# A change to a kernel

A Trainium2 kernel in raw Bass. Each change is traced through the code before it is run; then its result is given, and at the end why.

## The inputs

From the reference program:

~~~python
D_MODEL = 2048
BATCH = 1
SEQ = 256
DEPTH = 1
N_BRANCH = 4
MIX_W = D_MODEL // 4
POOL_GROUPS = 4
POOL_WINDOWS = (2, 4, 8, 16)
POOL_GC = MIX_W // POOL_GROUPS
POOL_OUT = D_MODEL // POOL_GROUPS
CONF_W = MIX_W
CONF_KERNEL = 31
SC_W = MIX_W
SC_KERNEL = 3
FN_GROUPS = 4
FN_GC = MIX_W // FN_GROUPS
OFF_A = 0
OFF_B = OFF_A + MIX_W
OFF_C = OFF_B + 2 * CONF_W
OFF_D = OFF_C + 3 * SC_W
OFF_G = OFF_D + MIX_W
N_IN = OFF_G + N_BRANCH * D_MODEL
N_GROUPS = 4
EXPERTS_PER_GROUP = 8
N_EXPERTS = N_GROUPS * EXPERTS_PER_GROUP
TOP_K = 2
D_EXPERT = D_MODEL // 4
EXPERT_BLOCK = 128
EPS = 1e-6
kernel_name = "hybrid_pool_conformer_shortconv_fnet_hmoe_adaln"
_drawn_inputs = setup_inputs
def setup_inputs(seed: int = 0) -> dict:
    key = jax.random.key(seed)
    ks = iter(jax.random.split(key, 32))
    L, D = DEPTH, D_MODEL
    def nrm(shape, scale):
        return jax.random.normal(next(ks), shape, jnp.float32) * scale
    return {
        "x": nrm((BATCH, SEQ, D), 1.0),
        "c": nrm((BATCH, D), 1.0),
        "ada_w": nrm((L, D, 6 * D), 0.5 * D ** -0.5),
        "ada_b": nrm((L, 6 * D), 0.01),
        "norm1_g": 1.0 + nrm((L, D), 0.02),
        "w_in": nrm((L, D, N_IN), D ** -0.5),
        "pool_w": nrm((L, POOL_GROUPS, POOL_GC, POOL_OUT), POOL_GC ** -0.5),
        "pool_scale": 1.0 + nrm((L, D), 0.02),
        "conf_dw_w": nrm((L, CONF_KERNEL, CONF_W), CONF_KERNEL ** -0.5),
        "conf_dw_b": nrm((L, CONF_W), 0.01),
        "conf_ln_g": 1.0 + nrm((L, CONF_W), 0.02),
        "conf_ln_b": nrm((L, CONF_W), 0.01),
        "conf_w_out": nrm((L, CONF_W, D), CONF_W ** -0.5),
        "sc_conv_w": nrm((L, SC_KERNEL, SC_W), SC_KERNEL ** -0.5),
        "sc_w_out": nrm((L, SC_W, D), SC_W ** -0.5),
        "fnet_w_out": nrm((L, MIX_W, D), MIX_W ** -0.5),
        "w_o": nrm((L, D, D), D ** -0.5),
        "norm2_g": 1.0 + nrm((L, D), 0.02),
        "rg_w": nrm((L, D, N_GROUPS), D ** -0.5),
        "rg_b": nrm((L, N_GROUPS), 0.01),
        "re_w": nrm((L, D, N_EXPERTS), D ** -0.5),
        "re_b": nrm((L, N_EXPERTS), 0.01),
        "exp_w1": nrm((L, N_EXPERTS, D, D_EXPERT), D ** -0.5),
        "exp_w3": nrm((L, N_EXPERTS, D, D_EXPERT), D ** -0.5),
        "exp_w2": nrm((L, N_EXPERTS, D_EXPERT, D), D_EXPERT ** -0.5),
        "final_g": 1.0 + nrm((D,), 0.02),
    }
def setup_inputs(seed=0):
    import zlib
    import numpy as np
    out = dict(_drawn_inputs(seed))
    spreads = {}
    factors = {'pool_scale': 16.62,
     'conf_dw_b': 8.0,
     'conf_ln_g': 21.099,
     'conf_ln_b': 34.809,
     'rg_b': 22.033,
     're_b': 30.777,
     'final_g': 7.459,
     'norm2_g': 4.314}
    for name, (base, spread) in spreads.items():
        noise = np.random.default_rng([zlib.crc32(name.encode()), seed]).standard_normal(out[name].shape)
        drawn = base * np.exp(spread * noise) if base else spread * noise
        out[name] = __import__('jax').numpy.asarray(drawn.astype(out[name].dtype))
    for name, factor in factors.items():
        out[name] = (out[name] * factor).astype(out[name].dtype)
    return out
~~~

## The kernel

This version passes the check below. Parts that the changes do not touch are left out, as marked.

~~~python
from contextlib import ExitStack
import concourse.bass as bass
from concourse import mybir
F32 = mybir.dt.float32
F32R = mybir.dt.float32r
BF16 = mybir.dt.bfloat16
I32 = mybir.dt.int32
ALU = mybir.AluOpType
ACT = mybir.ActivationFunctionType
AX_X = mybir.AxisListType.X
P = 128
D = 2048
S = 256
KT = D // P
TT = S // P
MIX = D // 4
MT = MIX // P
N_BRANCH = 4
# ... lines 19 to 26 left out
SLOT = 4096
N_SLOT = 7
W_SLOTS = 4
BW = 4
ADA = 5
H_HI = 6
AHEAD = 3
GATE_PIECES = KT // 2
ADA_FIRST = 4
NWIN = 64
# ... lines 37 to 46 left out
C_PS, C_DWB, C_LNG, C_LNB, C_SCW = 128, 144, 148, 152, 156
C_DW = 168
N_COL = C_DW + CONF_K * MT
# ... lines 50 to 54 left out
def build(nc, x, c, ada_w, ada_b, norm1_g, w_in, pool_w, pool_scale, conf_dw_w, conf_dw_b, conf_ln_g,
          conf_ln_b, branch_w, sc_conv_w, w_o, norm2_g, rg_w, rg_b, re_w, re_b, exp_w1, exp_w3,
          exp_w2, final_g, keep_consts, mix_consts, iota_const, out):
    with ExitStack() as ctx:
        def sb(name, shape, dt=F32):
            return ctx.enter_context(nc.sbuf_tensor(name, shape, dt))
        def sem(name):
            return ctx.enter_context(nc.semaphore(name))
# ... lines 63 to 65 left out
        r_b = sb("r_b", [P, KT * S])
        r_m = sb("r_m", [P, 4096 + 2048 + 2176 + 2048])
        r_c = sb("r_c", [P, N_MIXC])
        keep = sb("keep", [P, N_KEEP])
        col = sb("col", [P, N_COL])
        mod = sb("mod", [P, 6, KT])
        scale1 = sb("scale1", [P, KT])
        scale2 = sb("scale2", [P, KT])
        ccol = sb("ccol", [P, KT])
        stat = sb("stat", [P, 32])
        def slot(s):
            return ring[:, s, :]
        hT = r_h[:, :].rearrange("p (c t) -> p c t", c=KT)
# ... lines 79 to 87 stand in the diff
        o = 6144 + MT * (S + CONF_K - 1)
        cxpad = r_m[:, o:o + MT * (S + SC_K - 1)].rearrange("p (c t) -> p c t", c=MT)
        pq = r_m[:, 6144:6144 + 2048].rearrange("p (q n) -> p q n", q=4)
        diag = r_m[:, 8320:8320 + 2048].rearrange("p (c k) -> p c k", c=KT)
        acc = r_m[:, 8320:8320 + 2048]
        iota = r_m[:, 8320:8320 + 512]
        YS = r_m[:, 0:KT * PADDED].rearrange("p (c j) -> p c j", c=KT)
        e0 = KT * PADDED
        rw = r_m[:, e0:e0 + KT * 36].rearrange("p (c n) -> p c n", c=KT)
        silu_sb = r_m[:, e0 + 576:e0 + 832]
        logitT = r_m[0:36, e0 + 576:e0 + 832]
# ... lines 99 to 105 left out
        h_hi = at("h_hi", [P, KT, S], F32R, H_HI * SLOT * 4)
        h_lo = at("h_lo", [P, KT, S], F32R, N_SLOT * SLOT * 4)
# ... lines 108 to 110 left out
        m_hi_a, m_hi_b = (at(f"m_hi_{i}", [P, KT // 2, S], F32R, i * SLOT * 4) for i in (5, 6))
        m_lo = at("m_lo", [P, KT, S], F32R, 147456)
# ... lines 113 to 118 left out
        xparts = at("xparts", [P, 3, TT, D], BF16, 90112)
# ... lines 120 to 124 left out
        h_sb = [r_m[:, e0:e0 + 512], r_c[:, 2688:3200]]
        selw = r_b[:, 1024:3072]
        fgrow = r_b[:, 2048:4096]
        squares = r_b[:, 0:2048]
        remain = r_b
        ii = keep[:, K_II:K_II + 64]
        ident, ones, tri = keep[:, 0:128], keep[:, 128:256], keep[:, 256:384]
# ... lines 132 to 148 left out
        ps = ctx.enter_context(nc.psum_tensor("ps", [P, 8, 512], F32))
        def tiles(b, n=2):
            return ps[:, b:b + n, :].rearrange("p b (h t) -> p (b h) t", t=S)
# ... lines 152 to 156 left out
        ada_tile = [sem(f"ada_tile{i}") for i in range(2)]
        w_in_sem = [sem(f"w_in_sem{i}") for i in range(W_SLOTS)]
        w_used = sem("w_used")
        h_split = sem("h_split")
        h_parts = sem("h_parts")
        g_hi_done = sem("g_hi_done")
        g_lo_done = sem("g_lo_done")
# ... lines 164 to 169 stand in the diff
        xn_ready = sem("xn_ready")
        xT_done = sem("xT_done")
        xT_saved = sem("xT_saved")
        summed = sem("summed")
        mod_ready = sem("mod_ready")
        h_ready = sem("h_ready")
        unit_saved = sem("unit_saved")
        y_done = sem("y_done")
        y_saved = sem("y_saved")
# ... lines 179 to 192 left out
        row_done = sem("row_done")
        row_saved = sem("row_saved")
# ... lines 195 to 260 left out
        UNIT_COLS = [OFF_B + MIX, OFF_B, OFF_C + MIX, OFF_C + 2 * MIX, OFF_C, OFF_D, OFF_A]
        N_UNIT = len(UNIT_COLS)
# ... lines 263 to 265 left out
        UNITS = N_UNIT + 16
        def u_bank(n):
            return 4 * (n % 2)
        def y_bank(n):
            return 4 * (n % 2) + 2
        block = ctx.enter_context(nc.Block())
        @block.sync
        def _(sp):
            def load_ada(v, k, s, done):
                sp.dma_start(slot(s).rearrange("p (k n) -> p k n", k=2),
                             ada_v[:, 2 * k:2 * k + 2, bass.ds(v * D, D)]).then_inc(done, 16)
            def load_w(q, half, first):
                sp.dma_start(slot(q % W_SLOTS).rearrange("p (k n) -> p k n", k=8),
                             win_v[:, 8 * half:8 * half + 8, bass.ds(first, MIX)]
# ... lines 280 to 298 left out
            def gate_w(g, x):
                q = G0 + x
                if isinstance(g, int) and x < W_SLOTS and g == 0:
                    sp.wait_ge(w_used, q - W_SLOTS + 1)
                else:
                    sp.wait_ge(g_used, 4 * (x - W_SLOTS + 1) + 32 * g)
                load_w(q, x % 2, OFF_G + x // 2 * MIX + g * D)
            def ada_tiles(vec, k, n, used):
                for i in range(n):
                    sp.wait_ge(acc_step, used + k + i - 1)
                    sp.dma_start(slot(ADA)[:, i % 2 * D:(i % 2 + 1) * D], ada_v[:, k + i, vec * D:(vec + 1) * D]
                                 ).then_inc(ada_tile[i % 2], 16)
            gate_w(0, 0)
            load_ada_more(13)
            load_ada_more(14)
            gate_w(0, 1)
            load_ada_more(15)
            for j in range(4):
                gate_w(0, 2 * j + 2)
                ada_tiles(SC2, 4 * j, 2, 64)
# ... lines 319 to 324 stand in the diff
                for j in range(4):
                    for x in (2 * j + 2, 2 * j + 3):
                        if x < 8 or not last:
                            gate_w(g, x)
                    if not last:
                        for i in range(2):
                            sp.wait_ge(acc_step, 80 + 2 * j + i - 1 + 8 * (g - 1))
                            sp.dma_start(slot(ADA)[:, i * D:(i + 1) * D],
                                         ada_kp[bass.ds((g - 1) * 8 + 2 * j + i, 1), :, GT2 * D:(GT2 + 1) * D]
                                         .rearrange("k p n -> (k p) n")).then_inc(ada_tile[i], 16)
                    if j % 2 == 0:
                        sp.wait_ge(y_done, 4 * g + j)
                        sp.dma_start(slot(BW).rearrange("p (k n) -> p k n", k=4),
                                     br_v[bass.ds(g - 1, 1), :, :, j * MIX:(j + 2) * MIX]
                                     .rearrange("b p k n -> (b p) k n")).then_inc(bw_in, 16)
            with sp.Fori(1, N_BRANCH - 1) as g:
                branch_loads(g, False)
            branch_loads(N_BRANCH - 1, True)
            for n in range(8):
                if n == 2:
# ... lines 345 to 351 stand in the diff
                if n < W_SLOTS:
                    sp.wait_ge(g_used, 4 * (32 + n - W_SLOTS + 1))
                else:
                    sp.wait_ge(g_used, 128 + 4 * (n - W_SLOTS + 1))
                sp.dma_start(slot((WO0 + n) % W_SLOTS).rearrange("p (k n) -> p k n", k=2),
                             wo_v[:, 2 * n:2 * n + 2, :]).then_inc(w_in_sem[(WO0 + n) % W_SLOTS], 16)
            def load_w13(e, c):
                for m, w in enumerate((e1_v, e3_v)):
                    sp.dma_start(chunk(c % 4)[:, m * 1024:(m + 1) * 1024].rearrange("p (k n) -> p k n", k=2),
                                 w[bass.ds(e, 1), :, 2 * c:2 * c + 2, :].rearrange("e p k n -> (e p) k n")
                                 ).then_inc(w13_in[c % 4], 16)
            def load_w2(e, q):
                sp.dma_start(chunk(4 + q).rearrange("p (f n) -> p f n", f=FT),
                             e2_v[bass.ds(e, 1), :, :, q * MIX:(q + 1) * MIX].rearrange("e p f n -> (e p) f n")
                             ).then_inc(w2_in[q], 16)
            for s in (2, 3, 0, 1):
                if s == 1:
                    sp.wait_ge(wo_done, 8)
                else:
                    sp.wait_ge(g_used, 128 + 4 * (5 + (s - 2) % 4))
# ... lines 372 to 381 left out
            with sp.Fori(1, MAXPASS) as p:
                with sp.If(p < n_pass):
                    before = sp.value_load(etab[0:1, bass.ds(p - 1, 1)], min_val=0, max_val=NE - 1)
                    e = sp.value_load(etab[0:1, bass.ds(p, 1)], min_val=0, max_val=NE - 1)
# ... lines 386 to 392 left out
            last_e = sp.value_load(etab[0:1, bass.ds(n_pass - 1, 1)], min_val=0, max_val=NE - 1)
# ... lines 394 to 397 left out
            sp.dma_start(fgrow, final_g.rearrange("(o d) -> o d", o=1).broadcast_to([P, D])).then_inc(fg_in, 16)
            for t in range(TT):
                sp.wait_ge(fin_ready, t + 1)
                sp.dma_start(out_v[:, t, :], slot(2)[:, t * D:(t + 1) * D]).then_inc(out_done, 16)
# ... lines 402 to 414 left out
        def _(pe):
            mm = nc.tensor.matmul
# ... lines 417 to 421 left out
            nc.tensor.transpose(ps[:, 7, 320:336], crow, ident[0:KT, 0:KT]).then_inc(cols_t, 1)
# ... lines 423 to 454 left out
            def unit_N(n, loaded):
                for half in range(2):
                    q = (2 * n + half) % W_SLOTS
                    pe.wait_ge(w_in_sem[q], loaded)
                    w = slot(q).rearrange("p (k n) -> p k n", k=8)
                    for kk in range(8):
                        k = 8 * half + kk
                        for t in range(TT):
                            last = mm(ps[:, u_bank(n) + t, :], hT[:, k, t * P:(t + 1) * P], w[:, kk, :],
# ... lines 464 to 466 left out
            for n in range(5):
                if n >= 2:
                    pe.wait_ge(unit_saved, n - 1)
                unit_T(n, 16 * (n // 2 + 1))
                if n == 3:
                    pe.wait_ge(conv_done, 1)
                    for m in range(MT):
                        last = mm(ps[:, y_bank(n), 0:S], ones, brT[:, 1, m, :], start=(m == 0), stop=(m == MT - 1))
                    last.then_inc(ln_sum, 1)
                if n == 4:
                    pe.wait_ge(ln_step, 1)
                    pe.wait_ge(sc_done, 1)
                    for m in range(MT):
                        last = mm(ps[:, y_bank(n), 0:S], ones, pq[:, m, 0:S], start=(m == 0), stop=(m == MT - 1))
                    last.then_inc(ln_sum, 1)
            sum_ada(2, 3)
            for n in (5, 6):
                pe.wait_ge(unit_saved, n - 1)
                unit_N(n, 16 * (n // 2 + 1))
            pe.wait_ge(unit_saved, 6)
# ... lines 487 to 489 left out
            for q in range(4):
                b = (2, 3, 6, 7)[q]
                for t in range(TT):
                    last = mm(ps[:, b, :], tmp[0][:, t * MIX + q * P:t * MIX + (q + 1) * P], dftp[:, t, :],
                              start=(t == 0), stop=(t == TT - 1))
                last.then_inc(dft_done, 1)
            pe.wait_ge(unit_saved, 7)
            pt = tiles(0)
            for q in range(4):
                for t in range(TT):
                    last = mm(pt[:, q, :], tmp[1][:, t * MIX + q * P:t * MIX + (q + 1) * P], pool_c[:, t, q, :],
# ... lines 501 to 510 stand in the diff
                mm(tiles(2)[:, q, :], dftc[:, 0:128], pq[:, q, 0:S], start=True, stop=False)
# ... lines 512 to 534 stand in the diff
            for j in range(4):
                n = N_UNIT + j
                if j == 1:
                    pe.wait_ge(pool_ready, 1)
                elif j >= 2:
# ... lines 540 to 546 stand in the diff
                if j >= 2:
# ... lines 548 to 581 stand in the diff
            for k in range(KT):
                last = mm(ps[:, 6, k:k + 1], acc[:, k * P:(k + 1) * P], ones[:, 0:1], start=True, stop=True)
# ... lines 584 to 589 stand in the diff
                hi = g_hi[y % 4][:, (n % 2) * MIX:(n % 2 + 1) * MIX]
                o = (y % 4) * 1024 + (n % 2) * MIX
                lo = g_lo[:, (WO0 + y // 4) % W_SLOTS, o:o + MIX]
                m_hi = (m_hi_a, m_hi_b)[k // 8][:, k % 8, t * P:(t + 1) * P]
# ... lines 594 to 609 stand in the diff
                for n in range(4):
                    for k in (14, 15):
                        last = wo_products(k, t, n)
                    last.then_inc(wo_done, 1)
            pe.wait_ge(x1_ready, 8)
            for t in range(TT):
                pe.wait_ge(xn2_ready, t + 1)
            for b in range(8):
                for k in (2 * b, 2 * b + 1):
                    for t in range(TT):
                        last = nc.tensor.transpose(tiles(b, 1)[:, k % 2, t * P:(t + 1) * P],
                                                   xn2[:, t, k * P:(k + 1) * P], ident)
                last.then_inc(h2_t, 1)
            pe.wait_ge(iota_in, 48)
            for k in range(KT):
                if k % 2 == 0:
                    pe.wait_ge((h2_ready, h2_readyV)[k // 2 % 2], 2 * (k // 4) + 2)
                mm(ps[0:36, 0, 0:S], rw[:, k, :], h2T[:, k, :], start=(k == 0), stop=False)
            mm(ps[0:36, 0, 0:S], lrow[0:1, :], ones[0:1, :].unsqueeze(1).broadcast_to([1, TT, P]), start=False,
               stop=True).then_inc(logit_done, 1)
            pe.wait_ge(logit_saved, 1)
            for t in range(TT):
                last = nc.tensor.transpose(ps[:, 1, t * 36:(t + 1) * 36], logitT[:, t * P:(t + 1) * P],
                                           ident[0:36, 0:36])
# ... lines 634 to 636 left out
            mm(ps[:, 1, 0:32], tri, mall[:, 0, :], start=True, stop=True)
            mm(ps[:, 1, 32:64], ones, mall[:, 0, :], start=True, stop=False)
            mm(ps[:, 1, 32:64], tri, mall[:, 1, :], start=False, stop=True)
            mm(ps[0:32, 2, 0:P], mall[:, 0, :], ones, start=True, stop=False)
            mm(ps[0:32, 2, 0:P], mall[:, 1, :], ones, start=False, stop=True).then_inc(pos_done, 1)
            pe.wait_ge(cnt_ready, 1)
            mm(ps[:, 3, 0:32], ct[:, 0, :], tri[0:32, 0:32], start=True, stop=True)
            mm(ps[0:32, 3, 32:33], tri[0:32, 0:32], ct[:, 0, 0:1], start=True, stop=True)
            mm(ps[0:32, 3, 33:34], tri[0:32, 0:32], ct[:, 1, 0:1], start=True, stop=True).then_inc(start_done, 1)
            pe.wait_ge(pass_hot, 1)
            mm(ps[0:1, 2, 0:MAXPASS], keep[0:32, K_IDX:K_IDX + 1], eh[:, 0, :], start=True, stop=True)
            mm(ps[0:1, 2, 64:64 + MAXPASS], ones[0:32, 0:1], eh[:, 1, :], start=True, stop=True)
            mm(ps[0:1, 2, 128:129], ones[0:32, 0:1], ct[:, 1, 0:1], start=True, stop=True).then_inc(pass_done, 1)
            gat = ps[:, 0, :].rearrange("p (c n) -> p c n", n=NWIN)
            ye = ps[:, 4:8, :].rearrange("p b (c n) -> p (b c) n", n=P)
            def gather(half):
                for kk in range(HALF):
# ... lines 654 to 741 left out
        def _(act):
# ... lines 743 to 766 left out
            for t in range(TT):
                A(x_in[:, t, :], x_in[:, t, :], ACT.Copy, scale=stat[:, 2 + t:3 + t]).then_inc(xn_ready, 1)
            for b in range(8):
                act.wait_ge(xT_done, b + 1)
                A(r_h[:, b * 512:(b + 1) * 512], ps[:, b, :], ACT.Copy).then_inc(xT_saved, 1)
# ... lines 772 to 778 left out
            A(tmp[0], ps[:, 0:2, :], ACT.Sigmoid).then_inc(unit_saved, 1)
            act.wait_ge(w_used, 2 * (3))
            act.wait_ge(unit_saved, 2)
            A(tmp[0], ps[:, 0:2, :], ACT.Copy).then_inc(unit_saved, 1)
            act.wait_ge(conv_done, 2)
            act.wait_ge(sc_done, 1)
            A(pq[:, :, 0:S], brT[:, 1, :, :], ACT.Square).then_inc(ln_step, 1)
            act.wait_ge(inv_ready, 2)
            A(tmp[1][:, 0:S], tmp[1][:, 0:S], ACT.Sqrt).then_inc(root_done, 1)
            act.wait_ge(conv_done, 3)
            for m in range(MT):
                A(brT[:, 1, m, :], brT[:, 1, m, :], ACT.Silu, bias=col[:, C_LNB + m:C_LNB + m + 1],
                  scale=col[:, C_LNG + m:C_LNG + m + 1]).then_inc(conf_ready, 1)
            act.wait_ge(w_used, 2 * (6))
            act.wait_ge(unit_saved, 5)
            A(tmp[0], ps[:, 4:6, :], ACT.Copy).then_inc(unit_saved, 1)
            act.wait_ge(w_used, 2 * (7))
            A(tmp[1], ps[:, 0:2, :], ACT.Copy).then_inc(unit_saved, 1)
            act.wait_ge(acc_step, 64)
            A(h_hi[:, :, :], hT, ACT.Copy).then_inc(h_split, 1)
            for q in range(4):
                act.wait_ge(dft_done, q + 1)
                act.wait_ge(ln_sum, 2)
                A(pq[:, q, :], ps[:, (2, 3, 6, 7)[q], :], ACT.Copy).then_inc(dft_saved, 1)
            act.wait_ge(pool_done, 1)
            A(r_b[:, 0:1024], ps[:, 0:2, :], ACT.Copy).then_inc(pool_ready, 1)
            act.wait_ge(dft_done, 5)
            A(r_b[:, 3072:4096], ps[:, 2:4, :], ACT.Copy).then_inc(dft_saved, 1)
            def gate(g, last):
                for j in range(4):
                    for x in range(8 * j + AHEAD, 8 * j + 8 + AHEAD):
                        if x < 32 or not last:
                            gate_high(g, x)
# ... lines 812 to 823 stand in the diff
                    act.wait_ge(w_in_sem[q % W_SLOTS], 16 * (q // W_SLOTS + 1) + 32 * g)
                if not (isinstance(g, int) and 32 * g + x < 4):
                    act.wait_ge(g_used, x - 3 + 32 * g)
                A(g_hi[x % 4], slot(q % W_SLOTS)[:, (x % 4) * 1024:(x % 4 + 1) * 1024], ACT.Copy
                  ).then_inc(g_hi_done, 1)
            def wo_high(y):
                q = WO0 + y // 4
                if y % 4 == 0:
                    act.wait_ge(w_in_sem[q % W_SLOTS], 16 * (q // W_SLOTS + 1))
                act.wait_ge(g_used, 128 + y - 3)
# ... lines 834 to 841 stand in the diff
            gate(0, False)
# ... lines 843 to 853 stand in the diff
                act.wait_ge(x1_ready, 4 * t + 4)
                A(xn2[:, t, :], x1[:, t, :], ACT.Square, accum_out=stat[:, 4 + t:5 + t]).then_inc(sq_done, 1)
            for t in range(TT):
                r = stat[:, 6 + t:7 + t]
                act.wait_ge(inv_ready, 3 + t)
                A(r, r, ACT.Sqrt).then_inc(root_done, 1)
                act.wait_ge(root_done, 3 + t)
                A(xn2[:, t, :], x1[:, t, :], ACT.Copy, scale=stat[:, 6 + t:7 + t]).then_inc(xn2_ready, 1)
            act.wait_ge(xn2_ready, 2)
            act.wait_ge(x1_ready, 8)
            A(xparts[:, 0, :, :], xn2, ACT.Copy).then_inc(parts_act, 1)
            for b in range(0, 8, 2):
                act.wait_ge(h2_t, b + 1)
                for k in (2 * b, 2 * b + 1):
                    A(h2T[:, k, :], tiles(b, 1)[:, k % 2, :], ACT.Identity, bias=mod[:, SH2, k:k + 1],
# ... lines 869 to 874 left out
            A(xparts[:, 1, :, :].rearrange("p t d -> p (t d)"), remain[:, :], ACT.Copy).then_inc(parts_act, 1)
            act.wait_ge(table_ready, 1)
            A(sel_e, sel[:, :, 0:NWIN], ACT.Copy).then_inc(sel_ready, 1)
            for half in range(2):
                act.wait_ge(xs_ready, half + 1)
                A(xe[:, half * HALF:(half + 1) * HALF, 0:NWIN], xs, ACT.Copy).then_inc(xhi_done, 1)
            act.wait_ge(selw_t, 1)
            A(wT[:, :, :], tiles(4), ACT.Copy).then_inc(wT_ready, 1)
            def xe_high(p, half):
                act.wait_ge(xs_ready, 2 * p + half + 1)
                A(xe[:, half * HALF:(half + 1) * HALF, 0:NWIN], xs, ACT.Copy).then_inc(xhi_done, 1)
            def select(p):
                off = act.value_load(otab[0:1, bass.ds(p + 2, 1)], min_val=0, max_val=PAIRS)
                act.wait_ge(gathered, 2 * p + 2)
                A(sel_e, sel[:, :, bass.ds(off, NWIN)], ACT.Copy).then_inc(sel_ready, 1)
# ... lines 890 to 892 left out
            def pieces(p, later):
# ... lines 894 to 908 left out
                A(h_sb[0], ps[:, 2, :], ACT.Copy).then_inc(h1_saved, 1)
# ... lines 910 to 917 left out
            for i in range(4):
                b = 4 * (i % 2)
                act.wait_ge(yT_done, i + 1)
                A(yn[:, i, 0:1024], ps[:, b:b + 2, :], ACT.Copy).then_inc(yT_savedA, 1)
# ... lines 922 to 931 left out
        def _(v):
            V = nc.vector
            steps = [0]
            def step(ins):
                steps[0] += 1
                ins.then_inc(chain_v, 1)
                v.wait_ge(chain_v, steps[0])
            v.wait_ge(cols_t, 1)
            V.tensor_copy(col[:, :], ps[:, 7, 0:N_COL]).then_inc(cols_ready, 1)
# ... lines 941 to 945 left out
            def ada_chunk(s, k, first):
                w = slot(s).rearrange("p (k n) -> p k n", k=2)
                for i in range(2):
                    kk = 2 * k + i
                    if kk == 0:
                        ins = V.tensor_scalar(acc, w[:, i, :], ccol[:, kk:kk + 1], None, ALU.mult)
                    else:
                        ins = V.scalar_tensor_tensor(out=acc, in0=w[:, i, :], scalar=ccol[:, kk:kk + 1], in1=acc,
                                                     op0=ALU.mult, op1=ALU.add)
                    yield ins
            for n in range(ADA0):
# ... lines 957 to 959 left out
                for i, ins in enumerate(ada_chunk(3 + n % ADA_FIRST, n % 8, n % 8 == 0)):
                    ins.then_inc(acc_step, 1)
                    v.wait_ge(acc_step, 2 * n + i + 1)
                if n % 8 == 7:
                    m = n // 8
                    v.wait_ge(summed, m + 1)
                    V.tensor_tensor(mod[:, m, :], ps[:, 2, 0:KT], col[:, C_ADA + m * KT:C_ADA + (m + 1) * KT],
                                    ALU.add).then_inc(mod_ready, 1)
            v.wait_ge(mod_ready, 2)
            V.scalar_tensor_tensor(out=scale1[:, :], in0=mod[:, SC1, :], scalar=1.0, in1=col[:, C_N1:C_N1 + KT],
                                   op0=ALU.add, op1=ALU.mult).then_inc(cols_ready, 1)
            V.memset(r_m[:, 6144:6144 + MT * (S + CONF_K - 1) + MT * (S + SC_K - 1)], 0.0).then_inc(cols_ready, 1)
            v.wait_ge(cols_ready, 4)
            def ada_more_chunk(n):
# ... lines 974 to 976 left out
                for i, ins in enumerate(ada_chunk(5 + n % 2, n % 8, n % 8 == 0)):
                    ins.then_inc(acc_step, 1)
                    v.wait_ge(acc_step, 2 * (ADA0 + n) + i + 1)
            def save_mod(m, bank):
                v.wait_ge(summed, m + 1)
                V.tensor_tensor(mod[:, m, :], ps[:, bank, 0:KT], col[:, C_ADA + m * KT:C_ADA + (m + 1) * KT],
                                ALU.add).then_inc(mod_ready, 1)
# ... lines 984 to 986 left out
            v.wait_ge(unit_saved, 1)
            step(V.tensor_tensor(vpad[:, :, 15:15 + S], tiles(4), tmp[0].rearrange("p (c t) -> p c t", c=MT), ALU.mult))
            v.sem_inc(unit_saved, 1)
            c0 = steps[0]
            for j in range(CONF_K):
                for m in range(MT):
                    wcol = col[:, C_DW + j * MT + m:C_DW + j * MT + m + 1]
                    if j:
                        v.wait_ge(chain_v, c0 + (j - 1) * MT + m + 1)
                        ins = V.scalar_tensor_tensor(out=brT[:, 1, m, :], in0=vpad[:, m, j:j + S], scalar=wcol,
                                                     in1=brT[:, 1, m, :], op0=ALU.mult, op1=ALU.add)
                    else:
                        ins = V.tensor_scalar(brT[:, 1, m, :], vpad[:, m, 0:S], wcol,
                                              col[:, C_DWB + m:C_DWB + m + 1], ALU.mult, ALU.add)
                    ins.then_inc(chain_v, 1)
# ... lines 1002 to 1007 left out
            v.wait_ge(unit_saved, 3)
            step(V.tensor_tensor(cxpad[:, :, 1:1 + S], tiles(4), tmp[0].rearrange("p (c t) -> p c t", c=MT), ALU.mult))
            v.sem_inc(unit_saved, 1)
            z = tmp[0].rearrange("p (c t) -> p c t", c=MT)
            c0 = steps[0]
            for j in range(SC_K):
                for m in range(MT):
                    wcol = col[:, C_SCW + j * MT + m:C_SCW + j * MT + m + 1]
                    if j:
                        v.wait_ge(chain_v, c0 + (j - 1) * MT + m + 1)
                        ins = V.scalar_tensor_tensor(out=z[:, m, :], in0=cxpad[:, m, j:j + S], scalar=wcol,
                                                     in1=z[:, m, :], op0=ALU.mult, op1=ALU.add)
                    else:
                        ins = V.tensor_scalar(z[:, m, :], cxpad[:, m, 0:S], wcol, None, ALU.mult)
                    ins.then_inc(chain_v, 1)
# ... lines 1023 to 1027 left out
            mrow = tmp[1][:, 0:S]
            step(V.tensor_scalar(mrow, ps[:, lb, 0:S], 1.0 / MIX, None, ALU.mult))
            V.tensor_tensor(brT[:, 1, :, :], brT[:, 1, :, :], mrow.unsqueeze(1).broadcast_to([P, MT, S]),
                            ALU.subtract).then_inc(conv_done, 1)
            v.wait_ge(w_used, 2 * (5))
            V.tensor_tensor(brT[:, 2, :, :], tiles(0), z, ALU.mult).then_inc(unit_saved, 1)
            v.wait_ge(ln_sum, 2)
            step(V.tensor_scalar(mrow, ps[:, y_bank(4), 0:S], 1.0 / MIX, EPS, ALU.mult, ALU.add))
# ... lines 1036 to 1038 left out
            V.tensor_tensor(brT[:, 1, :, :], brT[:, 1, :, :], mrow.unsqueeze(1).broadcast_to([P, MT, S]),
                            ALU.mult).then_inc(conv_done, 1)
# ... lines 1041 to 1043 left out
            def ada_one(k, loaded, before, kcol):
                v.wait_ge(ada_tile[k % 2], loaded)
                w = slot(ADA)[:, k % 2 * D:(k % 2 + 1) * D]
                if k == 0:
                    ins = V.tensor_scalar(acc, w, kcol, None, ALU.mult)
                else:
                    ins = V.scalar_tensor_tensor(out=acc, in0=w, scalar=kcol, in1=acc, op0=ALU.mult, op1=ALU.add)
                ins.then_inc(acc_step, 1)
                v.wait_ge(acc_step, before + 1)
            def gate_low(g, x):
                q = (G0 + x // 4) % W_SLOTS
                v.wait_ge(g_hi_done, x + 1 + 32 * g)
                V.tensor_tensor(g_lo[:, q, (x % 4) * 1024:(x % 4 + 1) * 1024],
                                slot(q)[:, (x % 4) * 1024:(x % 4 + 1) * 1024], g_hi[x % 4].bitcast(F32),
                                ALU.subtract).then_inc(g_lo_done, 1)
            v.wait_ge(h_split, 1)
            v.wait_ge(w_used, G0)
            for i in range(4):
                V.tensor_tensor(h_lo[:, 4 * i:4 * i + 4, :], hT[:, 4 * i:4 * i + 4, :],
                                h_hi[:, 4 * i:4 * i + 4, :].bitcast(F32), ALU.subtract).then_inc(h_parts, 1)
            for x in range(AHEAD):
                gate_low(0, x)
            ADA_AT = {8 + 3 * k // 2: (k,) for k in range(16)}
            for j in range(4):
                n = N_UNIT + j
                for i in range(8):
                    gate_low(0, 8 * j + AHEAD + i)
# ... lines 1071 to 1084 stand in the diff
            def branch_gate(g, last):
                for j in range(4):
                    n = N_UNIT + j
                    for i in range(8):
                        x = 8 * j + AHEAD + i
                        if x < 32 or not last:
                            gate_low(g, x)
                        else:
                            wo_low(x - 32)
                        if not last and i in (2, 5):
# ... lines 1095 to 1100 stand in the diff
                    V.tensor_tensor(gy, ps[:, y_bank(n):y_bank(n) + 2, :].rearrange("p b n -> p (b n)"), gy,
# ... lines 1102 to 1111 stand in the diff
                V.tensor_tensor(g_lo[:, q, (y % 4) * 1024:(y % 4 + 1) * 1024],
# ... lines 1113 to 1121 stand in the diff
                branch_gate(g, False)
            save_mod(GT2, 6)
            v.wait_ge(mod_ready, 6)
            V.tensor_tensor(diag, ident.unsqueeze(1).broadcast_to([P, KT, P]),
# ... lines 1126 to 1141 stand in the diff
                    prod = slot(5)[:, (n % 2) * MIX:(n % 2 + 1) * MIX]
                    step(V.tensor_tensor(prod, ps[:, 4 * t + n, :], gt1row[:, n * MIX:(n + 1) * MIX], ALU.mult))
                    x1n = x1[:, t, n * MIX:(n + 1) * MIX]
                    V.tensor_tensor(x1n, x1n, prod, ALU.add).then_inc(x1_ready, 1)
            for t in range(TT):
                v.wait_ge(sq_done, 3 + t)
                step(V.tensor_scalar(stat[:, 6 + t:7 + t], stat[:, 4 + t:5 + t], 1.0 / D, EPS, ALU.mult, ALU.add))
                V.reciprocal(stat[:, 6 + t:7 + t], stat[:, 6 + t:7 + t]).then_inc(inv_ready, 1)
            for b in range(1, 8, 2):
                v.wait_ge(h2_t, b + 1)
                for k in (2 * b, 2 * b + 1):
                    V.tensor_scalar(h2T[:, k, :], tiles(b, 1)[:, k % 2, :], scale2[:, k:k + 1], mod[:, SH2, k:k + 1],
                                    ALU.mult, ALU.add).then_inc(h2_readyV, 1)
            def b8(ap, n):
                return ap.unsqueeze(2).broadcast_to([P, TT, n])
            def first_of(out_hot, key, least, n):
                step(V.scalar_tensor_tensor(out=key, in0=key, scalar=-float(PER_GROUP), in1=io8[:, :, 0:n],
                                            op0=ALU.mult, op1=ALU.add))
# ... lines 1160 to 1172 left out
            step(V.tensor_reduce(rs[:, 2, :], r8[:, :, 1, 0:4], AX_X, ALU.add))
            step(V.reciprocal(rs[:, 3, :], rs[:, 2, :]))
            for t in range(TT):
                step(V.tensor_tensor(ra[:, t, :, :], lg[:, t, 4:36].rearrange("p (g e) -> p g e", g=4),
                                     r8[:, t, 2, 0:4].unsqueeze(2).broadcast_to([P, 4, PER_GROUP]), ALU.mult))
            le = r8[:, :, 0, :]
            v.wait_ge(r_exp, 1)
            for t in range(TT):
                step(V.tensor_reduce(r8[:, t, 0, :], ra[:, t, :, :].rearrange("p g e -> p e g"), AX_X, ALU.add))
# ... lines 1182 to 1196 left out
            V.tensor_tensor(ra[:, :, :, :].rearrange(flat), m1[:, :, :, :].rearrange(flat),
                            m2[:, :, :, :].rearrange(flat), ALU.add).then_inc(mask_ready, 1)
# ... lines 1199 to 1206 left out
            for w in range(2, MAXWIN):
                ins = V.scalar_tensor_tensor(out=ct[:, 1, :], in0=ct[:, 0, :], scalar=float(w * NWIN), in1=ct[:, 1, :],
# ... lines 1209 to 1211 left out
            ins.then_inc(cnt_ready, 1)
# ... lines 1213 to 1263 left out
            def xs_made(p, half):
                ks = slice(half * HALF, (half + 1) * HALF)
                v.wait_ge(gathered, 2 * p + half + 1)
                if not (isinstance(p, int) and 2 * p + half == 0):
                    v.wait_ge(xe_ready, 2 * p + half)
                V.tensor_tensor(xs, gat, wide(scale2[:, ks], HALF), ALU.mult).then_inc(xe_step, 1)
                v.wait_ge(xe_step, 2 * p + half + 1)
                V.tensor_tensor(xs, xs, wide(mod[:, SH2, ks], HALF), ALU.add).then_inc(xs_ready, 1)
            def xe_low(p, half):
                ks = slice(half * HALF, (half + 1) * HALF)
                v.wait_ge(xhi_done, 2 * p + half + 1)
                V.tensor_tensor(xe[:, ks, NWIN:2 * NWIN], xs, xe[:, ks, 0:NWIN].bitcast(F32), ALU.subtract
                                ).then_inc(xe_ready, 1)
            def save_output(p, off, q):
                v.wait_ge(w2_used, 4 * p + q + 5)
                V.tensor_tensor(YS[:, 4 * q:4 * q + 4, bass.ds(off, NWIN)], ye[:, 4 * q:4 * q + 4, :],
                                wide(mod[:, GT2, 4 * q:4 * q + 4], 4), ALU.mult).then_inc(ye_saved, 1)
# ... lines 1281 to 1333 left out
            def add_moe(t, n):
                v.wait_ge(comb_done, 4 * t + n + 1)
                x1n = x1[:, t, n * MIX:(n + 1) * MIX]
                V.tensor_tensor(x1n, x1n, ps[:, 4 * t + n, :], ALU.add).then_inc(x2_ready, 1)
            def last_norm(t):
# ... lines 1339 to 1344 left out
                V.scalar_tensor_tensor(out=slot(2)[:, t * D:(t + 1) * D], in0=x1[:, t, :], scalar=r,
                                       in1=fgrow, op0=ALU.mult, op1=ALU.mult).then_inc(fin_ready, 1)
# ... lines 1347 to 1353 left out
def constants():
# ... lines 1355 to 1366 left out
    for q, w in enumerate(POOL_WINDOWS):
        left = w // 2
        lo, hi = np.clip(t - left, 0, S), np.clip(t + w - left, 0, S)
# ... lines 1370 to 1406 left out
~~~

## The check

Each version is built for the chip and then run in the instruction-level simulator with its race detector on. The run must end, and the outputs must be finite and agree with the reference within bounds. A version can fail by a data race, a semaphore race, a deadlock, NaN or inf, wrong values, a read of memory that it has not written, or a refusal by the build. The simulator fills memory that was never written with NaN and refuses most reads of bytes that still belong to an earlier tile.

## Change 1, to the kernel above

~~~diff
--- before.py
+++ after.py
@@ -79,9 +79,9 @@
         x1 = r_h[:, :].rearrange("p (t d) -> p t d", t=TT)
         brT = r_b[:, :].rearrange("p (b c t) -> p b c t", b=N_BRANCH, c=MT)
         xn2 = r_b[:, :].rearrange("p (t d) -> p t d", t=TT)
-        mergedT = r_m[:, 0:4096].rearrange("p (c t) -> p c t", c=KT)
+        merged = r_m[:, 0:4096].rearrange("p (t d) -> p t d", t=TT)
         x_in = r_m[:, 0:4096].rearrange("p (t d) -> p t d", t=TT)
-        h2T = mergedT
+        h2T = r_m[:, 0:4096].rearrange("p (c t) -> p c t", c=KT)
         tmp = [r_m[:, 4096:5120], r_m[:, 5120:6144]]
         gt1row = ring[:, 5, 2048:4096]
         vpad = r_m[:, 6144:6144 + MT * (S + CONF_K - 1)].rearrange("p (c t) -> p c t", c=MT)
@@ -164,6 +164,9 @@
         g_used = sem("g_used")
         m_hi_done = sem("m_hi_done")
         m_parts = sem("m_parts")
+        merged_t = sem("merged_t")
+        ps_in = sem("ps_in")
+        pw_ready = sem("pw_ready")
         bw_in = sem("bw_in")
         cols_t = sem("cols_t")
         cols_ready = sem("cols_ready")
@@ -319,6 +322,8 @@
                 if j == 0:
                     sp.dma_start(slot(BW)[:, 0:2048].rearrange("p (q n) -> p q n", q=4),
                                  pool_w.rearrange("q c n -> c q n")).then_inc(bw_in, 16)
+                    sp.dma_start(slot(BW)[:, 2048:4096],
+                                 pool_scale.rearrange("(o d) -> o d", o=1).broadcast_to([P, D])).then_inc(ps_in, 16)
                 gate_w(0, 2 * j + 3)
                 ada_tiles(SC2, 4 * j + 2, 2, 64)
             def branch_loads(g, last):
@@ -345,7 +350,7 @@
                     sp.wait_ge(g_used, 8 * 16)
                     sp.dma_start(x1, x_v).then_inc(x_again, 16)
                 if n == 3:
-                    sp.wait_ge(row_done, 1)
+                    sp.wait_ge(row_done, 2)
                     sp.dma_start(iota, iota_const).then_inc(iota_in, 16)
                     sp.dma_start(rw[:, :, 0:4], rg_w.rearrange("(k p) n -> p k n", p=P)).then_inc(iota_in, 16)
                     sp.dma_start(rw[:, :, 4:36], re_w.rearrange("(k p) n -> p k n", p=P)).then_inc(iota_in, 16)
@@ -501,10 +506,9 @@
                               start=(t == 0), stop=(t == TT - 1))
             last.then_inc(pool_done, 1)
             def gate_y(n, kts, lhs, rhs):
-                y = tiles(y_bank(n))
-                for f in range(4):
+                for t in range(TT):
                     for k in range(kts):
-                        last = mm(y[:, f, :], lhs(k, f), rhs(k), start=(k == 0), stop=(k == kts - 1))
+                        last = mm(ps[:, y_bank(n) + t, :], lhs(k, t), rhs(k), start=(k == 0), stop=(k == kts - 1))
                 return last
             pe.wait_ge(dft_saved, 4)
             for q in range(4):
@@ -512,23 +516,22 @@
                 last = mm(tiles(2)[:, q, :], dftc[:, 128:256], pq[:, q, S:2 * S], start=False, stop=True)
             last.then_inc(dft_done, 1)
             def gate_unit(g, j):
-                u = tiles(u_bank(N_UNIT + j))
+                b = u_bank(N_UNIT + j)
                 for i in range(GATE_PIECES):
                     pe.wait_ge(g_lo_done, 8 * j + i + 1 + 32 * g)
                     hi = g_hi[i % 4]
                     lo = g_lo[:, (G0 + 2 * j + i // 4) % W_SLOTS, (i % 4) * 1024:(i % 4 + 1) * 1024]
                     for kk in range(2):
                         k = 2 * i + kk
-                        if j == 0 and isinstance(g, int) and g == 0 and k % 4 == 0:
+                        if j == 0 and g == 0 and k % 4 == 0:
                             pe.wait_ge(h_parts, k // 4 + 1)
-                        for f in range(4):
-                            o = kk * MIX + f * P
-                            mm(u[:, f, :], hi[:, o:o + P], h_hi[:, k, :], start=(k == 0 and f % 2 == 0), stop=False,
-                               skip_group_check=True)
-                            mm(u[:, f, :], hi[:, o:o + P], h_lo[:, k, :], start=False, stop=False,
-                               skip_group_check=True)
-                            last = mm(u[:, f, :], lo[:, o:o + P], h_hi[:, k, :], start=False, stop=(k == KT - 1),
-                                      skip_group_check=True)
+                        cols = slice(kk * MIX, (kk + 1) * MIX)
+                        for t in range(TT):
+                            h = h_hi[:, k, t * P:(t + 1) * P]
+                            mm(ps[:, b + t, :], h, hi[:, cols], start=(k == 0), stop=False)
+                            mm(ps[:, b + t, :], h, lo[:, cols], start=False, stop=False)
+                            last = mm(ps[:, b + t, :], h_lo[:, k, t * P:(t + 1) * P], hi[:, cols], start=False,
+                                      stop=(k == KT - 1))
                     last.then_inc(g_used, 1)
             pw = slot(BW)[:, 0:2048].rearrange("p (q n) -> p q n", q=4)
             bw = slot(BW).rearrange("p (k n) -> p k n", k=4)
@@ -540,7 +543,7 @@
                     pe.wait_ge(unit_saved, n - 1)
                 gate_unit(0, j)
                 if j == 0:
-                    pe.wait_ge(bw_in, 16)
+                    pe.wait_ge(pw_ready, 1)
                     pe.wait_ge(pool_ready, 1)
                     sum_ada(3, y_bank(n))
                     pe.wait_ge(mod_ready, 4)
@@ -548,34 +551,48 @@
                     pe.wait_ge(y_saved, j - 1)
                 if j == 1:
                     pe.wait_ge(dft_saved, 5)
-                last = gate_y(n, 1, lambda k, f: pw[:, j, f * P:(f + 1) * P], lambda k: brT[:, 0, j, :])
+                last = gate_y(n, 1, lambda k, t: brT[:, 0, j, t * P:(t + 1) * P], lambda k: pw[:, j, :])
                 last.then_inc(y_done, 1)
             pe.wait_ge(y_saved, 3)
             pe.wait_ge(acc_step, 80)
             for k in range(KT):
                 last = mm(ps[:, 6, k:k + 1], acc[:, k * P:(k + 1) * P], ones[:, 0:1], start=True, stop=True)
             last.then_inc(summed, 1)
+            def turn_merged(j):
+                pe.wait_ge(y_saved, 13 + j)
+                mt = tiles(y_bank(N_UNIT + j))
+                for c in range(4):
+                    for t in range(TT):
+                        last = nc.tensor.transpose(mt[:, c, t * P:(t + 1) * P],
+                                                   merged[:, t, j * MIX + c * P:j * MIX + (c + 1) * P], ident)
+                last.then_inc(merged_t, 1)
+            def gate_row(half):
+                for m in range(2):
+                    o = 8 * half + 4 * m
+                    last = mm(ps[:, 4 + m, :], ones, diag[:, o:o + 4, :], start=True, stop=True)
+                last.then_inc(row_done, 1)
             def branch_gate(g):
                 for j in range(4):
                     n = N_UNIT + j
                     pe.wait_ge(unit_saved, N_UNIT - 1 + j + 4 * g)
                     gate_unit(g, j)
-                    if j == 3 and isinstance(g, int):
+                    if g == N_BRANCH - 1 and j > 0:
+                        turn_merged(j - 1)
+                    if g == N_BRANCH - 1 and j == 3:
                         pe.wait_ge(diag_ready, 1)
-                        pe.wait_ge(y_saved, 15)
                         pe.wait_ge(unit_saved, UNITS - 1)
-                        for m in range(4):
-                            last = mm(ps[:, 4 + m, :], ones, diag[:, 4 * m:4 * m + 4, :], start=True, stop=True)
-                        last.then_inc(row_done, 1)
+                        gate_row(0)
                     if j % 2 == 0:
                         pe.wait_ge(bw_in, 16 * (2 * (g - 1) + j // 2 + 2))
                     pe.wait_ge(y_saved, 4 * g + j - 1)
+                    if g == N_BRANCH - 1 and j >= 2:
+                        pe.wait_ge(m_parts, j - 1)
                     if j == 0:
                         pe.wait_ge(mod_ready, 5)
-                    last = gate_y(n, MT, lambda k, f: bw[:, k, (j % 2) * MIX + f * P:(j % 2) * MIX + (f + 1) * P],
-                                  lambda k: r_b[:, bass.ds(g * MT * S + k * S, S)])
+                    last = gate_y(n, MT, lambda k, t: brT[:, g, k, t * P:(t + 1) * P],
+                                  lambda k: bw[:, k, (j % 2) * MIX:(j % 2 + 1) * MIX])
                     last.then_inc(y_done, 1)
-            with pe.Fori(1, N_BRANCH - 1) as g:
+            for g in range(1, N_BRANCH - 1):
                 branch_gate(g)
             pe.wait_ge(y_saved, 11)
             pe.wait_ge(acc_step, 96)
@@ -584,6 +601,10 @@
             last.then_inc(summed, 1)
             pe.wait_ge(mod_ready, 6)
             branch_gate(N_BRANCH - 1)
+            pe.wait_ge(row_saved, 1)
+            gate_row(1)
+            pe.wait_ge(row_saved, 2)
+            pe.wait_ge(m_parts, 3)
             pe.wait_ge(row_saved, 1)
             def wo_products(k, t, n):
                 y = 2 * k + n // 2
@@ -594,16 +615,23 @@
                 mm(ps[:, 4 * t + n, :], m_hi, hi, start=(k == 0), stop=False)
                 mm(ps[:, 4 * t + n, :], m_hi, lo, start=False, stop=False)
                 return mm(ps[:, 4 * t + n, :], m_lo[:, k, t * P:(t + 1) * P], hi, start=False, stop=(k == KT - 1))
-            for y in range(28):
+            def wo_piece(y, t):
+                for n in (2 * (y % 2), 2 * (y % 2) + 1):
+                    last = wo_products(y // 2, t, n)
+                return last
+            for y in range(4):
                 pe.wait_ge(g_lo_done, 128 + y + 1)
-                if y % 8 == 0:
-                    pe.wait_ge(m_parts, y // 8 + 1)
+                wo_piece(y, 1)
+                if y == 1:
+                    turn_merged(3)
+            pe.wait_ge(unit_saved, UNITS)
+            pe.wait_ge(m_parts, 4)
+            for y in range(4):
+                wo_piece(y, 0).then_inc(g_used, 1)
+            for y in range(4, 28):
+                pe.wait_ge(g_lo_done, 128 + y + 1)
                 for t in (1, 0):
-                    if y == 0 and t == 0:
-                        pe.wait_ge(y_saved, 16)
-                        pe.wait_ge(unit_saved, UNITS)
-                    for n in (2 * (y % 2), 2 * (y % 2) + 1):
-                        last = wo_products(y // 2, t, n)
+                    last = wo_piece(y, t)
                 last.then_inc(g_used, 1)
             pe.wait_ge(g_lo_done, 128 + 32)
             for t in range(TT):
@@ -812,12 +840,12 @@
                         else:
                             wo_high(x - 32)
                     n = N_UNIT + j
-                    if last and j >= 2:
-                        merged_high(j - 2)
                     act.wait_ge(g_used, 8 * (j + 1) + 32 * g)
                     if not (isinstance(g, int) and 4 * g + j < 2):
                         act.wait_ge(y_saved, 4 * g + j - 1)
                     A(tmp[n % 2], ps[:, u_bank(n):u_bank(n) + 2, :], ACT.Sigmoid).then_inc(unit_saved, 1)
+                    if last and j > 0:
+                        merged_high(j - 1)
             def gate_high(g, x):
                 q = G0 + x // 4
                 if x % 4 == 0:
@@ -834,8 +862,8 @@
                 A(g_hi[y % 4], slot(q % W_SLOTS)[:, (y % 4) * 1024:(y % 4 + 1) * 1024], ACT.Copy
                   ).then_inc(g_hi_done, 1)
             def merged_high(j):
-                act.wait_ge(y_saved, 13 + j)
-                A((m_hi_a, m_hi_b)[j // 2][:, j % 2 * 4:j % 2 * 4 + 4, :], mergedT[:, 4 * j:4 * j + 4, :], ACT.Copy
+                act.wait_ge(merged_t, j + 1)
+                A((m_hi_a, m_hi_b)[j // 2][:, j % 2 * 4:j % 2 * 4 + 4, :], tiles(y_bank(N_UNIT + j)), ACT.Copy
                   ).then_inc(m_hi_done, 1)
             for x in range(AHEAD):
                 gate_high(0, x)
@@ -843,11 +871,11 @@
             with act.Fori(1, N_BRANCH - 1) as g:
                 gate(g, False)
             gate(N_BRANCH - 1, True)
-            merged_high(2)
-            act.wait_ge(row_done, 1)
-            A(gt1row, ps[:, 4:8, :], ACT.Copy).then_inc(row_saved, 1)
+            for h in range(2):
+                act.wait_ge(row_done, h + 1)
+                A(gt1row[:, h * 1024:(h + 1) * 1024], ps[:, 4:6, :], ACT.Copy).then_inc(row_saved, 1)
+            merged_high(3)
             wo_high(AHEAD)
-            merged_high(3)
             for y in range(AHEAD + 1, 32):
                 wo_high(y)
             for t in range(TT):
@@ -1071,14 +1099,15 @@
                     for k in ADA_AT.get(8 * j + i, ()):
                         ada_one(k, 16 * (k // 2 + 1), 64 + k, ccol[:, k:k + 1])
                 if j == 0:
+                    v.wait_ge(bw_in, 16)
+                    v.wait_ge(ps_in, 16)
+                    V.tensor_tensor(slot(BW)[:, 0:2048], slot(BW)[:, 0:2048], slot(BW)[:, 2048:4096], ALU.mult
+                                    ).then_inc(pw_ready, 1)
                     save_mod(SH2, y_bank(n))
                 v.wait_ge(y_done, j + 1)
                 v.wait_ge(unit_saved, n + 1)
-                for f in range(4):
-                    ins = V.scalar_tensor_tensor(out=mergedT[:, 4 * j + f, :], in0=tiles(y_bank(n))[:, f, :],
-                                                 scalar=col[:, C_PS + 4 * j + f:C_PS + 4 * j + f + 1],
-                                                 in1=tmp[n % 2][:, f * S:(f + 1) * S], op0=ALU.mult, op1=ALU.mult)
-                ins.then_inc(y_saved, 1)
+                V.tensor_tensor(merged[:, :, j * MIX:(j + 1) * MIX], ps[:, y_bank(n):y_bank(n) + 2, :],
+                                tmp[n % 2].rearrange("p (t d) -> p t d", t=TT), ALU.mult).then_inc(y_saved, 1)
             save_mod(SC2, 6)
             V.memset(acc, 0.0).then_inc(acc_zero, 1)
             v.wait_ge(acc_zero, 1)
@@ -1095,6 +1124,8 @@
                             k = 2 * j + i // 4
                             ada_one(k + 16, 128 + 16 * (k // 2 + 1) + 64 * (g - 1), 80 + k + 8 * (g - 1),
                                     ccol[:, bass.ds(8 * (g - 1) + k, 1)])
+                    if last and j > 0:
+                        merged_low(j - 1)
                     v.wait_ge(y_done, 4 * g + j + 1)
                     v.wait_ge(unit_saved, n + 1 + 4 * g)
                     gy = tmp[n % 2]
@@ -1102,10 +1133,8 @@
                                     ALU.mult).then_inc(merge_step, 1)
                     v.wait_ge(merge_step, 4 * g + j - 3)
                     v.wait_ge(y_saved, 4 * g + j - 3)
-                    m = r_m[:, j * 1024:(j + 1) * 1024]
-                    V.tensor_tensor(m, m, gy, ALU.add).then_inc(y_saved, 1)
-                    if last and j == 2:
-                        merged_low(0)
+                    m = merged[:, :, j * MIX:(j + 1) * MIX]
+                    V.tensor_tensor(m, m, gy.rearrange("p (t d) -> p t d", t=TT), ALU.add).then_inc(y_saved, 1)
             def wo_low(y):
                 q = (WO0 + y // 4) % W_SLOTS
                 v.wait_ge(g_hi_done, 128 + y + 1)
@@ -1113,9 +1142,8 @@
                                 slot(q)[:, (y % 4) * 1024:(y % 4 + 1) * 1024], g_hi[y % 4].bitcast(F32),
                                 ALU.subtract).then_inc(g_lo_done, 1)
             def merged_low(j):
-                v.wait_ge(y_saved, 13 + j)
                 v.wait_ge(m_hi_done, j + 1)
-                V.tensor_tensor(m_lo[:, 4 * j:4 * j + 4, :], mergedT[:, 4 * j:4 * j + 4, :],
+                V.tensor_tensor(m_lo[:, 4 * j:4 * j + 4, :], tiles(y_bank(N_UNIT + j)),
                                 (m_hi_a, m_hi_b)[j // 2][:, j % 2 * 4:j % 2 * 4 + 4, :].bitcast(F32), ALU.subtract
                                 ).then_inc(m_parts, 1)
             with v.Fori(1, N_BRANCH - 1) as g:
@@ -1126,16 +1154,13 @@
                             mod[:, GT1, :].unsqueeze(2).broadcast_to([P, KT, P]), ALU.mult).then_inc(diag_ready, 1)
             branch_gate(N_BRANCH - 1, True)
             wo_low(AHEAD)
-            merged_low(1)
-            merged_low(2)
-            wo_low(AHEAD + 1)
             merged_low(3)
-            for y in range(AHEAD + 2, 32):
+            for y in range(AHEAD + 1, 32):
                 wo_low(y)
             step(V.scalar_tensor_tensor(out=scale2[:, :], in0=mod[:, SC2, :], scalar=1.0, in1=col[:, C_N2:C_N2 + KT],
                                         op0=ALU.add, op1=ALU.mult))
             v.wait_ge(x_again, 16)
-            v.wait_ge(row_saved, 1)
+            v.wait_ge(row_saved, 2)
             for t in range(TT):
                 for n in range(4):
                     v.wait_ge(wo_done, 4 * t + n + 1)
~~~

### Trace

1. The hunks in order.
 - Views: `mergedT` [P, channel, token] becomes `merged` [P, t, d] on r_m floats 0:4096. `h2T` keeps the old view.
 - Semaphores `merged_t`, `ps_in` and `pw_ready` are new.
 - SP loads `pool_scale` into the second half of slot 4. The iota load waits for `row_done` 2.
 - PE `gate_y` and `gate_unit` swap operands, with tokens on partitions and one bank per t.
 - PE gets `turn_merged` (transposes into y banks), `gate_row` in two halves on banks 4,5, a Python loop over g, and a new order for `wo` pieces 0..3.
 - ACT: `merged_high` reads the transposed PSUM banks, and the gt1row copy is split in two.
 - - **DVE**: `pool_w` is multiplied by the scale, the merge writes use the new layout, and `merged_low` reads PSUM and writes `m_lo[:, 4 * j:4 * j + 4, :]`; `merged_low(1)` and `merged_low(2)` move inside the last `branch_gate`.

2. Pool weights. DVE waits `bw_in` 16 and `ps_in` 16, multiplies in place, then increments `pw_ready`; PE waits `pw_ready` 1 before the first `gate_y`. Column q*512+n of the weights meets entry q*512+n of the scale, which is the channel order. The next load into slot 4 is at g=1, j=0 and waits `y_done` 4, after the last read of `pw`. This closes.

3. Matmul shapes. In `gate_unit` the stationary operand is `h_hi[:, k, t*P:(t+1)*P]` (128 columns), the moving one has 512 columns, and the output is one full bank. `start=(k == 0)` falls on the first product of each bank, so each group owns its bank. `gate_y` has the same form, with brT as stationary operand. `brT[:, g, k, ...]` now needs an integer g, and the PE loop is `for g in range(1, N_BRANCH - 1)`. Legal.

4. Banks in the last branch (g=3), n=7..10. j=0: u 4,5 and y 6,7. j=1: u 0,1 and y 2,3. j=2 repeats j=0, and j=3 repeats j=1. `turn_merged(0)` runs after gate unit 1, waits `y_saved` 13 (12 earlier merges plus j=0) and writes banks 6,7, which DVE has finished reading. ACT copies them after `merged_t` 1; DVE reads them after `m_hi_done` 1. PE reuses 6,7 for y of j=2 only after `m_parts` 1. `turn_merged(1)` waits `y_saved` 14 and uses 2,3; y of j=3 waits `m_parts` 2. No bank is taken early.

5. Does the last branch deadlock? DVE at j=1 waits `m_hi_done` 1 before `y_done` 14. ACT reaches `merged_high(0)` after sigmoid 1, which needs `g_used` 112. PE has finished unit 1 by then and its transpose needs only `y_saved` 13, already given. At j=2, `merged_low(1)` needs `merged_t` 2, whose wait is `y_saved` 14, given at the end of DVE's j=1. At j=3, `turn_merged(2)` needs `y_saved` 15, given. `gate_row(0)` needs `diag_ready` (issued before the last branch) and `unit_saved` 22 (sigmoid j=2). No cycle.

6. The tail. PE waits `row_saved` 1, issues `gate_row(1)`, then waits `row_saved` 2 and `m_parts` 3. ACT issues both row copies before `merged_high(3)`. Pieces 0 and 1 need `g_lo_done` 130; `wo_low` 0..2 sit inside DVE's j=3 loop (x=32..34). `turn_merged(3)` follows piece 1 and waits `y_saved` 16. ACT then does `merged_high(3)` and `wo_high(3)` with `g_used` 128; DVE does `wo_low(3)`, then `merged_low(3)`. PE pieces 2 and 3 pass at `g_lo_done` 131 and 132. Banks 0..3 are written after `unit_saved` 23 and `m_parts` 4. The tail drains.

7. `m_hi_b` starts at slot 6, where `h_hi` starts. `merged_high(2)` now comes after the j=3 sigmoid, which waited `g_used` 8*4+96=128, so every read of `h_hi` is over. `m_hi_a` starts at slot 5, whose ada tiles were consumed before `acc_step` 96. Both close.

8. Where is `m_lo`? `at("m_lo", [P, KT, S], F32R, 147456)`. The ring has 7 slots of 16384 bytes, and `h_hi` at `H_HI * SLOT * 4` places slot 0 at byte 0, so the ring ends at 114688. `h_lo` lies at 114688, 16384 bytes long. r_b (4096 floats, 16384 bytes) then r_m are declared next. With r_h at 114688, r_b starts at 131072 and r_m at 147456. The declarations of ring and r_h are left out, but three offsets agree: slot 6, the 90112..114688 extent of `xparts`, and 147456. So `m_lo` covers r_m floats 0:4096, the bytes of `merged`. The old code had `m_lo[:, 4j:4j+4, :]` and `mergedT[:, 4j:4j+4, :]` on the same floats, an in-place subtraction.

9. Does the new layout keep that in place? `m_lo[:, 0:4, :]` is floats 0:1024. `merged[:, t, 0:512]` for j=0 is floats 0:512 and 2048:2560. So `merged_low(0)` also covers floats 512:1024, which are `merged[:, 0, 512:1024]`: token tile 0 of j=1. In DVE's last branch at j=1, the order is `if last and j > 0: merged_low(j - 1)`, then `V.tensor_tensor(m, m, gy..., ALU.add)` with m = `merged[:, :, 512:1024]`. The sum of branches 0..2 there is replaced by rounding remainders before branch 3 is added, and `turn_merged(1)` transposes the result.

10. More of the same. That add writes floats 512:1024, destroying `m_lo` chunks k=2,3, which PE reads in `wo_products`. At j=2, `merged_low(1)` writes floats 1024:2048, which is tile 0 of j=2 and j=3, before either gets its last add. Tile 0 thus loses three branches for channels 512..2047. The j=2 and j=3 adds then leave full-size sums in `m_lo` chunks k=4..7. `merged_low(2)` writes 2048:3072, which includes tile 1's j=1 (already turned) and j=0 (done), so nothing unread is lost there. `merged_low(3)` writes 3072:4096 after turn 3.

11. Is this also a race? `merged_low(0)` and the j=1 add are both on DVE, and no wait on `m_parts` stands between them. The gy product is issued between them and the add waits its `merge_step`. The Trainium skill describes the VectorE queue as strict FIFO, and notes that a same-engine read-after-write is unsafe with no semaphore but that one intervening DVE op removes the stale read. The old code signalled four merge writes with only the last one's `y_saved`, so later completion is taken to cover earlier ones. The PE transposes of turn 0 precede `merged_low(0)` through `merged_t` and `m_hi_done`. The overwrite is ordered, so it is deterministic.

12. Weighing. The waits drain and the banks are kept apart. The certain fault is the overlay of `m_lo` on `merged` in a different layout: finite numbers with most of token tile 0's mixer output missing three branches, and full-size values standing in for low parts. That error goes through `w_o` into x1 and the router, far beyond rounding. A race report on the overlaid bytes is the lesser possibility. The forecast is wrong values.

Verdict before the run: it gives wrong values (chance of passing: 4 in 100).

### Result

The version read memory that it had not written, or went out of bounds.

~~~text
RuntimeError: Attempt to read data for sbuf tensor r_m (id: 9) accessed memory that's potentially conflicting with
  - m_lo_56 (line 103, 
~~~

## Trying a fix

Steps 8 to 10 found this: the message sets m_lo_56 (placed at 147456) against r_m, the bytes of merged. A repair must keep remainders off unread sums; r_b, likely at 131072, fits because brT[:, j] is finished before merged_low(j). The message is cut.

~~~diff
--- before.py
+++ after.py
@@ -110,5 +110,5 @@
         pad_hi = at("pad_hi", [P, 1024], F32R, 172032)
         m_hi_a, m_hi_b = (at(f"m_hi_{i}", [P, KT // 2, S], F32R, i * SLOT * 4) for i in (5, 6))
-        m_lo = at("m_lo", [P, KT, S], F32R, 147456)
+        m_lo = at("m_lo", [P, KT, S], F32R, 131072)
         g_hi = [mix_hi[:, 0, :], mix_hi[:, 1, :], mix_hi[:, 2, :], pad_hi[:, :]]
         hi_a, lo_a = at("hi_a", [P, 2, 1024], F32R, 65536), at("lo_a", [P, 2, 1024], F32R, 73728)
~~~

Chunks 0 to 2 replace branches 0 to 2, whose products ended by y_done 12; chunk 3 follows y_done 16. xn2[:, 0] begins after wo_done 4, when only k 14 and 15 of m_lo are still read, in its other half; xn2[:, 1] waits for x1_ready 8. The address rests on left-out declarations, and an unseen alias or a second bank or ordering fault could remain. A pass is the likelier outcome. Chance of passing: 84 in 100.

The patched version passed the check.

The run confirms that the printed change with `m_lo` at 131072 passes the check; the patched version was not run on a chip. The patch cures the fault: the remainders no longer overwrite sums still to be used. It keeps the change whole and adds no wait, but gives up sharing bytes with `merged`. The address was inferred from left-out declarations. The layout of `merged` is another place to mend.

## Why change 1 failed

The rule comes from the check's statement that the simulator refuses most reads of bytes that still belong to an earlier tile. A tensor placed by offset over another may take only bytes whose earlier contents have no reader left. Before the change, `m_lo` and `mergedT` gave each j the same 1024 floats, so `merged_low(j)` covered only a block already fully added and copied to its high part.

A chip would be harmed too, by the code's own arithmetic: three branches' sums are replaced by remainders before use (not run).

The trace in hindsight. Steps 8 to 10 reached the real cause, and recounting their float ranges confirms them. Step 12 went wrong in its class: it said "The forecast is wrong values" and weighed only a race report as the alternative. Step 9 had already found an add that reads through `r_m` what `merged_low(0)` had just written through the separately placed `m_lo`. A refusal stops the run at such a read, before any output exists, so it is met first.

Step 11 reasoned partly from the old code's signalling. That code passed with the race detector on, which supports the inference for this check. For the chip, the argument rests on the wait for `merge_step` and on the Trainium skill's statements about the FIFO and one intervening DVE op. The add follows the `m_lo` write either way.

To carry over. When a view's layout changes over bytes that a second named tensor overlays piece by piece, compare each piece's float range with the reads still to come of what stood there before. If one remains, expect this simulator to refuse it, as it does most such reads, before any wrong value is compared.
